# A change to a kernel

A Trainium2 kernel in raw Bass. Each change is traced through the code before it is run; then its result is given, and at the end why.

## The inputs

From the reference program:

~~~python
D_MODEL = 1024
BATCH = 1
SEQ = 1024
DEPTH = 2
GRID_W = 64
CTX_LEN = 256
D_MIX = D_MODEL
CONV_WIDTH = D_MIX // 4
CONV_KERNEL = 31
ATTN_WIDTH = D_MIX // 2
ATTN_HEAD_DIM = 64
ATTN_HEADS = ATTN_WIDTH // ATTN_HEAD_DIM
ATTN_KV_HEADS = 2
ATTN_GROUP = ATTN_HEADS // ATTN_KV_HEADS
ATTN_WINDOW = 128
ATTN_BLOCK = 128
ROPE_THETA = 10000.0
GLA_WIDTH = D_MIX - CONV_WIDTH - ATTN_WIDTH
GLA_HEADS = 4
GLA_DV = GLA_WIDTH // GLA_HEADS
GLA_DK = GLA_DV // 2
GLA_LOW_RANK = 16
GLA_TAU = 16.0
GLA_CHUNK = 64
NORM_EPS = 1e-6
NEG_INF = -1e30
F32 = jnp.float32
IN_COLUMNS = (
    ('a_val', CONV_WIDTH), ('a_glu', CONV_WIDTH), ('a_gate', CONV_WIDTH),
    ('b_q', ATTN_WIDTH), ('b_k', ATTN_KV_HEADS * ATTN_HEAD_DIM), ('b_v', ATTN_KV_HEADS * ATTN_HEAD_DIM), ('b_gate', ATTN_WIDTH),
    ('c_q', GLA_HEADS * GLA_DK), ('c_k', GLA_HEADS * GLA_DK), ('c_v', GLA_WIDTH),
    ('c_lr_f', GLA_LOW_RANK), ('c_lr_b', GLA_LOW_RANK), ('c_gate', GLA_WIDTH),
)
CHUNK = 64
def setup_inputs(seed=0):
    out = dict(first_inputs(seed))
    for name, value in second_inputs(seed + 1).items():
        if name != "x":
            out[name + "_2"] = value
    return out
def setup_inputs(seed=0):
    import zlib
    import numpy as np
    out = dict(_drawn_inputs(seed))
    spreads = {}
    factors = {'norm1_g_2': 4.268,
     'a_vnorm_g_2': 24.273,
     'a_bs_2': 7.157,
     'b_scale_2': 5.646,
     'c_norm_g_2': 8.0,
     'norm2_g_2': 5.067,
     'conv_b_2': 8.0}
    for name, (base, spread) in spreads.items():
        noise = np.random.default_rng([zlib.crc32(name.encode()), seed]).standard_normal(out[name].shape)
        drawn = base * np.exp(spread * noise) if base else spread * noise
        out[name] = jnp.asarray(drawn.astype(out[name].dtype))
    for name, factor in factors.items():
        out[name] = (out[name] * factor).astype(out[name].dtype)
    return out
~~~

## The kernel

This version passes the check below. Parts that the changes do not touch are left out, as marked.

~~~python
import numpy as np
import concourse.bass as bass
from concourse import mybir
from concourse.alu_op_type import AluOpType as ALU
F32 = mybir.dt.float32
F32R = mybir.dt.float32r
ACT = mybir.ActivationFunctionType
AX = mybir.AxisListType.X
P = 128
D = 1024
DT = D // P
S, C = 1024, 256
T = S + C
CH_ALL = [(0, 512), (512, 512), (1024, 256)]
CH_LAT = CH_ALL[:2]
NBLK = S // P
# ... lines 17 to 20 left out
EPS = 1e-6
GD = 32
IN1 = ["glu0", "val0", "glu1", "val1", "gate0", "gate1", "bk", "bv",
       "q0", "bg0", "q1", "bg1", "q2", "bg2", "q3", "bg3",
       "lr", "cq", "ck", "cv0", "cv1", "cg0", "cg1"]
# ... lines 26 to 32 stand in the diff
NV2 = 200
NRAW, NSPL = 3, 3
def stream():
    seq = []
    for l in range(2):
        for i, n in enumerate(IN1):
            seq.append(("in1", l, i, 8, CH_ALL if l == 0 or n in KV1 else CH_LAT))
        for d in range(DT):
            seq.append(("out1", l, d, 8, CH_ALL if l == 0 else CH_LAT))
    for l in range(2):
        for i, n in enumerate(IN2):
# ... lines 44 to 55 stand in the diff
FIRST_CHUNK = np.cumsum([0] + [len(e[4]) for e in SEQ]).tolist()
def masks():
# ... lines 58 to 67 left out
    parts = [("ident", np.eye(P)), ("rot", rot), ("ones", np.full((P, P), 1.0 / D)),
# ... lines 69 to 112 left out
def two_mixers(nc, xT, cT, w_mod, w_in1, w_out1, w_up, vec1, vec2, vec3, sinks, gla_up,
# ... lines 114 to 124 left out
    w_hi = put("w_hi", 2 * 1024, F32R)
    w_lo = put("w_lo", 2 * 1024, F32R)
# ... lines 127 to 129 left out
    v3 = put("v3", 16)
    nsink = put("nsink", 16)
    mod = put("mod", 2 * 48)
# ... lines 133 to 137 left out
    x2 = x_[:, 0:DT * S].rearrange("p (j t) -> p j t", t=S)
# ... lines 139 to 142 left out
    h_hi = h_hi_[:, :].rearrange("p (j t) -> p j t", t=T)
    h_lo = h_lo_[:, :].rearrange("p (j t) -> p j t", t=T)
# ... lines 145 to 149 left out
    h2_hi = h2_hi_[:, :].rearrange("p (j t) -> p j t", t=S)
    h2_lo = h2_lo_[:, :].rearrange("p (j t) -> p j t", t=S)
# ... lines 152 to 172 left out
    n_t, n_h, n_sq = [a.take(T) for _ in range(2)], [a.take(T) for _ in range(2)], [a.take(T) for _ in range(2)]
    n_rs = a.take(T)
# ... lines 175 to 208 left out
    m_t, m_h, m_sq = [a.take(S) for _ in range(2)], [a.take(S) for _ in range(2)], [a.take(S) for _ in range(2)]
    m_rs = a.take(S)
# ... lines 211 to 221 left out
    re_kz = [a.take(S) for _ in range(2)]
    re_v, re_vz_ = a.take(S), a.take(2 * S)
    re_vz = re_vz_.rearrange("p (t g e) -> p t g e", g=2, e=P)
# ... lines 225 to 231 stand in the diff
    ff_up = [a.take(S + 2) for _ in range(4)]
    ff_c = [a.take(S) for _ in range(2)]
    psum = [nc.alloc_psum_tensor(f"bank{i}", [P, 512], F32) for i in range(8)]
    scratch = [nc.dram_tensor(f"residual{i}", [P, DT, S], F32, kind="Internal").ap() for i in range(3)]
# ... lines 236 to 242 stand in the diff
        kv_clear raw_ready rot_ready cosm_ready rope_ready kz_ready vt_ready vn_ready vz_ready
        sc_ready sca_copied scm_ready nmax_ready exp_ready p_ready pt_ready pt0_copied pt1_copied o_ready mixa_ready
# ... lines 245 to 252 left out
    sem = {n: nc.alloc_semaphore(n) for n in names}
# ... lines 254 to 259 left out
    ATT = [[(j, n, g) for j in range(4) for n in range(NTT if l == 0 else NBLK) for g in range(2)] for l in layers]
    ATT0 = [0, len(ATT[0])]
    def near(n):
        lo, hi = (max(n - 1, 0), min(n + 2, NBLK)) if n < NBLK else (0, 0)
# ... lines 264 to 266 left out
    def proj_index(l, name):
        return INDEX[("in1", l, IN1.index(name))]
    def psum_of(q):
        return psum[q % 3]
    with block:
        @block.sync
        def _(sp):
            def load_weights(g):
                kind, l, i, nk, _ = SEQ[g]
                if g >= 2:
                    sp.wait_ge(sem["w_split"], g - 1)
                src = {"in1": w_in1, "out1": w_out1, "in2": w_in2, "out2": w_out2, "up": w_ffn}.get(kind)
                if kind == "down":
                    grp, d = i
                    f0, f1 = GROUPS[grp]
                    src = w_down[l, d, :, f0 * P:f1 * P]
                else:
                    src = src[l, i]
                sp.dma_start(raw[:, (g % 2) * 1024:(g % 2) * 1024 + nk * P], src)\
                  .then_inc(sem[f"raw_in{g % 2}"], 16)
# ... lines 287 to 316 left out
                sp.wait_ge(sem["lo_ready"], 8 * (l + 1))
# ... lines 318 to 331 left out
            if not upto or upto[0] == "two":
                sp.wait_ge(sem["fin_ready"], 8)
                sp.dma_start(scratch[1], x2).then_inc(sem["store1"], 16)
                sp.dma_start(cst2, const[:, NC1:NC1 + 2048]).then_inc(sem["m_tables"], 16)
                for l in layers:
                    for i, name in enumerate(IN2):
                        if name == "sv0":
                            sp.wait_ge(sem["h_ready"], 8 * (3 + 2 * l))
# ... lines 340 to 349 left out
                    sp.wait_ge(sem["lo_ready"], 16 + 8 * (l + 1))
# ... lines 351 to 354 left out
                    for d in range(DT):
                        load_weights(INDEX[("out2", l, d)])
# ... lines 357 to 368 stand in the diff
                if not upto:
                    for j in range(DT):
                        sp.wait_ge(sem["fin_ready"], 8 + j + 1)
                        sp.dma_start(out[:, j], x2[:, j]).then_inc(sem["out_done"], 16)
# ... lines 373 to 384 left out
        @block.tensor
# ... lines 386 to 392 stand in the diff
                for ci, (t0, n) in enumerate(chunks):
                    q = FIRST_CHUNK[g] + ci
                    if q >= 3:
                        pe.wait_ge(sem[f"acc_free{q % 3}"], q // 3)
# ... lines 397 to 405 stand in the diff
                    n = 24 * l + m
                    pe.wait_ge(sem[f"wm_in{n % 4}"], 16 * (n // 4 + 1))
                    for kt in range(8):
# ... lines 409 to 411 left out
            def mean_square(n, chunks, sq=n_sq):
                for j in range(DT):
                    pe.wait_ge(sem["sq_ready"], 8 * n + j + 1)
                    for ci, (t0, w) in enumerate(chunks):
                        last = mm(psum[3 + ci][:, 0:w], k("ones"), sq[j % 2][:, t0:t0 + w], start=j == 0, stop=j == 7)
                    last.then_inc(sem["sq_used"], 1)
            pe.wait_ge(sem["cond_silu"], 1)
# ... lines 419 to 426 stand in the diff
                for j in range(2):
                    pe.wait_ge(sem["conv_ready"], 2 * l + j + 1)
                    for ci, (t0, w) in enumerate(chunks):
# ... lines 430 to 453 left out
                def scores(i):
                    j, n, g = ATT[l][i]
                    lo, hi, _ = near(n)
                    if ATT0[l] + i > 0:
                        pe.wait_ge(sem["sca_copied"], ATT0[l] + i)
                        pe.wait_ge(sem["scm_ready"], ATT0[l] + i)
                    q = at_q[:, n * P:(n + 1) * P]
                    last = mm(psum[3][:, 0:C], q, at_kz[g][:, S:T], start=True, stop=True)
# ... lines 462 to 480 stand in the diff
                        pe.wait_ge(sem["mixa_ready"], s // 2)
                    for c, kt in enumerate(keys):
                        last = mm(psum[7][:, 0:P], at_vz[:, kt, g, :], at_pt[i % 2][:, c * P:(c + 1) * P],
                                  start=g == 0 and c == 0, stop=g == 1 and c == len(keys) - 1)
                    last.then_inc(sem["o_ready"], 1)
                pe.wait_ge(sem["kz_ready"], l + 1)
                pe.wait_ge(sem["vz_ready"], l + 1)
                per = len(ATT[l]) // 4
                for j in range(4):
                    project(proj_index(l, f"q{j}"), h_hi, h_lo)
                    rotate(5 * l + 1 + j)
                    project(proj_index(l, f"bg{j}"), h_hi, h_lo)
                    pe.wait_ge(sem["rope_ready"], 5 * l + 2 + j)
# ... lines 494 to 503 stand in the diff
                pe.wait_ge(sem["proj_in"], l + 1)
                outs = l == 0
                for n, t in enumerate(GORD):
                    gt = NTT * l + n
                    ts = slice(t * P, (t + 1) * P)
# ... lines 509 to 513 left out
                    mm(psum[3][:, 0:256], gl_lr[:, ts], gl_up, start=True, stop=True).then_inc(sem["z_ready"], 1)
                    nc.tensor.transpose(psum[4][:, 0:P], x[:, 6, ts], ident)
                    nc.tensor.transpose(psum[4][:, P:2 * P], x[:, 7, ts], ident)
                    nc.tensor.transpose(psum[4][:, 2 * P:3 * P], gl_k[:, ts], ident).then_inc(sem["vk_ready"], 1)
# ... lines 518 to 530 left out
                    if full:
                        for h in range(4):
                            hs = slice(h * P, (h + 1) * P)
# ... lines 534 to 572 left out
                for j in range(2):
                    for ci, (t0, w) in enumerate(chunks):
                        m = m0 + j * len(chunks) + ci
                        pe.wait_ge(sem["gsq_ready"], m + 1)
# ... lines 577 to 584 stand in the diff
                if upto and upto[0] == "layer" and upto[1] == l:
                    return
            mean_square(2, CH_LAT, m_sq)
# ... lines 588 to 595 stand in the diff
                    for j in range(2):
# ... lines 597 to 616 left out
                for j in range(4):
# ... lines 618 to 641 left out
                    for hf in range(2):
# ... lines 643 to 645 left out
                        for g in range(2):
                            for n in range(4):
                                sl = slice((4 * hf + n) * P, (4 * hf + n + 1) * P)
# ... lines 649 to 664 left out
                        mm(psum[5][:, :], k("ones64"), ys, start=True, stop=True).then_inc(sem["re_mean"], 1)
                        pe.wait_ge(sem["re_sq_ready"], m + 1)
                        mm(psum[6][:, :], k("ones64"), re_sq, start=True, stop=True).then_inc(sem["re_var"], 1)
# ... lines 668 to 685 stand in the diff
            A = nc.scalar.activation
            steps = [0]
            def link(ins):
                steps[0] += 1
                ins.then_inc(sem["act_step"], 1)
                act.wait_ge(sem["act_step"], steps[0])
            def norm(n, xs, width, sq, rs, chunks):
                for j in range(DT):
                    if j >= 2 or n:
                        act.wait_ge(sem["sq_used"], 8 * n + j - 1 if j >= 2 else 8 * n)
# ... lines 696 to 712 stand in the diff
            for l in layers:
                if l:
                    act.wait_ge(sem["res_ready"], 8 * l)
# ... lines 716 to 723 stand in the diff
                    for ci, (t0, w) in enumerate(SEQ[g][4]):
                        q = FIRST_CHUNK[g] + ci
                        act.wait_ge(sem["acc_ready"], q + 1)
                        link(A(out_of(t0, w), psum_of(q)[:, 0:w], func, scale=scale))
                        act.sem_inc(sem[f"acc_free{q % 3}"], 1)
                act.wait_ge(sem["h_ready"], 8 * (l + 1))
                for j in range(2):
# ... lines 731 to 733 left out
                    for ci, (t0, w) in enumerate(SEQ[g][4]):
                        q = FIRST_CHUNK[g] + ci
                        act.wait_ge(sem["acc_ready"], q + 1)
                        link(A(cv_sig[:, t0:t0 + w], psum_of(q)[:, 0:w], ACT.Sigmoid))
                        act.sem_inc(sem[f"acc_free{q % 3}"], 1)
# ... lines 739 to 743 left out
                        act.wait_ge(sem["acc_ready"], q + 1)
# ... lines 745 to 747 left out
                end = chunks[-1][0] + chunks[-1][1]
# ... lines 749 to 757 left out
                for j in range(2):
                    act.wait_ge(sem["cn_ready"], 2 * l + j + 1)
                    A(cv_u[j][:, 0:end], cv_a[j][:, 0:end], ACT.Silu, scale=v1[:, l * NV1 + V1["ln_w"] + j:l * NV1 + V1["ln_w"] + j + 1],
                      bias=v1[:, l * NV1 + V1["ln_b"] + j:l * NV1 + V1["ln_b"] + j + 1]).then_inc(sem["csilu_ready"], 1)
# ... lines 762 to 774 left out
                per = len(ATT[l]) // 4
# ... lines 776 to 782 left out
                def exponentials(i):
                    j, n, g = ATT[l][i]
                    s = ATT0[l] + i
                    lo, hi, _ = near(n)
# ... lines 787 to 794 left out
                def copy_turned(i):
                    s = ATT0[l] + i
                    j, n, g = ATT[l][i]
                    lo, hi, _ = near(n)
# ... lines 799 to 802 left out
                    A(at_pt[i % 2][:, 0:m], psum[5][:, 0:m], ACT.Copy).then_inc(sem["pt0_copied"], 1)
# ... lines 804 to 845 left out
                for j in range(2):
                    for ci, (t0, w) in enumerate(chunks):
# ... lines 848 to 853 left out
                        A(gl_sq[:, 0:w], x[:, 6 + j, t0:t0 + w], ACT.Square).then_inc(sem["gsq_ready"], 1)
                        act.wait_ge(sem["gms_ready"], m + 1)
                        A(gl_rs[:, 0:w], psum[4][:, 0:w], ACT.Sqrt, bias=EPS).then_inc(sem["gsd_ready"], 1)
                if upto and upto[0] == "in" and upto[1] == l:
                    return
                end = chunks[-1][0] + chunks[-1][1]
                act.wait_ge(sem["gmix_ready"], 2 * (c0 + len(chunks)))
                for j in range(DT):
                    A(h_hi[:, j, 0:end], x[:, j, 0:end], ACT.Copy).then_inc(sem["hi_ready"], 1)
                if upto and upto[0] == "layer" and upto[1] == l:
                    return
            def evacuate2(g, dst, func, scale=1.0):
                for ci, (t0, w) in enumerate(SEQ[g][4]):
                    q = FIRST_CHUNK[g] + ci
                    act.wait_ge(sem["acc_ready"], q + 1)
                    link(A(dst[:, t0:t0 + w], psum_of(q)[:, 0:w], func, scale=scale))
                    act.sem_inc(sem[f"acc_free{q % 3}"], 1)
# ... lines 871 to 879 stand in the diff
            for l in layers:
                w2 = lambda name, i: v2[:, l * NV2 + V2[name] + i:l * NV2 + V2[name] + i + 1]
# ... lines 882 to 888 stand in the diff
                    act.sem_inc(sem["sg_ready"], 1)
                for j in range(2):
                    evacuate2(INDEX[("in2", l, 2 + j)], x2[:, j], ACT.Gelu_apprx_tanh)
# ... lines 892 to 897 left out
                A(sg_col, sg_col, ACT.Sqrt, bias=EPS, scale=1.0 / 256).then_inc(sem["sg_col_ready"], 1)
# ... lines 899 to 905 left out
                for j in range(4):
# ... lines 907 to 926 left out
                    for hf in range(2):
# ... lines 928 to 930 left out
                        A(ys, psum[7][:, :], ACT.Copy).then_inc(sem["re_ycopied"], 1)
                        act.wait_ge(sem["re_cent"], m + 1)
                        A(re_sq, ys, ACT.Square).then_inc(sem["re_sq_ready"], 1)
# ... lines 934 to 936 left out
                        A(re_rs, psum[6][:, :], ACT.Sqrt, bias=EPS).then_inc(sem["re_sd"], 1)
# ... lines 938 to 940 left out
                for j in range(DT):
# ... lines 942 to 948 stand in the diff
                    n = NF * l + f
                    if f >= 2:
                        act.wait_ge(sem["ff_conv"], n - 1)
                    for m in range(2):
                        evacuate2(INDEX[("up", l, 2 * f + m)], ff_up[2 * (f % 2) + m][:, 2:], ACT.Copy)
                    act.sem_inc(sem["ff_up_ready"], 1)
# ... lines 955 to 968 stand in the diff
            final(7, 8, 8)
        @block.vector
        def _(dve):
            V = nc.vector
            steps = [0]
            def link(ins):
# ... lines 975 to 988 stand in the diff
                b = v1[:, l * NV1 + V1["b_mod"]:l * NV1 + V1["b_mod"] + 24].unsqueeze(2).broadcast_to([P, 24, 2])
                link(V.tensor_tensor(m, psum[7][:, 0:48].rearrange("p (m r) -> p m r", r=2), b, ALU.add))
                V.tensor_scalar(mod[:, 48 * l + 16:48 * l + 32], mod[:, 48 * l + 16:48 * l + 32], 1.0, None, ALU.add)\
                 .then_inc(sem["mod_ready"], 1)
            dve.wait_ge(sem["params_in"], 112)
            dve.wait_ge(sem["x_in"], 16)
# ... lines 995 to 1001 stand in the diff
                dve.wait_ge(sem["h_ready"], 8 * (l + 1))
# ... lines 1003 to 1007 left out
                for j in range(2):
                    g = proj_index(l, f"val{j}")
                    nq = len(SEQ[g][4])
                    for ci, (t0, w) in enumerate(SEQ[g][4]):
                        q = FIRST_CHUNK[g] + ci
                        dve.wait_ge(sem["glu_ready"], GLU0[l] + j * nq + ci + 1)
                        dve.wait_ge(sem["acc_ready"], q + 1)
                        off = PAD + t0 if t0 < S else 3 * PAD + t0
                        link(V.tensor_tensor(cv_u[j][:, off:off + w], psum_of(q)[:, 0:w], cv_sig[:, t0:t0 + w], ALU.mult))
                        dve.sem_inc(sem[f"acc_free{q % 3}"], 1)
# ... lines 1018 to 1024 left out
                                ins = V.tensor_scalar(dst, src, vl("conv_w", 31 * j), vl("conv_b", j), ALU.mult, ALU.add)
                            else:
                                ins = V.scalar_tensor_tensor(dst, src, vl("conv_w", 31 * j + i), dst, ALU.mult, ALU.add)
# ... lines 1028 to 1046 left out
                def rope(n, ctx):
                    dve.wait_ge(sem["rot_ready"], n + 1)
                    dve.wait_ge(sem["cosm_ready"], n + 1)
                    for ci in range(2):
                        sl = slice(ci * 512, (ci + 1) * 512)
# ... lines 1052 to 1059 left out
                per = len(ATT[l]) // 4
                def front(i):
                    j, n, g = ATT[l][i]
                    s = ATT0[l] + i
                    lo, hi, m0 = near(n)
# ... lines 1065 to 1095 left out
                        V.tensor_copy(at_pt[i % 2][:, 512:wd], psum[6][:, 0:wd - 512]).then_inc(sem["pt1_copied"], 1)
                    else:
                        dve.sem_inc(sem["pt1_copied"], 1)
# ... lines 1099 to 1165 left out
                for n, t in enumerate(BORD):
                    gt = NTT * l + n
                    ts = slice(t * P, (t + 1) * P)
# ... lines 1169 to 1184 left out
                for j in range(2):
                    for ci, (t0, w) in enumerate(chunks):
# ... lines 1187 to 1189 left out
                        xs = x[:, 6 + j, t0:t0 + w]
                        link(V.tensor_tensor(xs, xs, gl_rs[:, 0:w], ALU.mult))
                        dve.sem_inc(sem["grn_ready"], 1)
                        V.scalar_tensor_tensor(xs, xs, vl("norm", j), gl_g[j][:, t0:t0 + w], ALU.mult, ALU.mult)\
# ... lines 1194 to 1197 left out
                for j in range(DT):
                    dve.wait_ge(sem["hi_ready"], 8 * l + j + 1)
                    V.tensor_tensor(h_lo[:, j, 0:end], x[:, j, 0:end], h_hi[:, j, 0:end].bitcast(F32), ALU.subtract)\
                     .then_inc(sem["lo_ready"], 1)
                for d in range(DT):
# ... lines 1203 to 1205 left out
                    for ci, (t0, w) in enumerate(SEQ[g][4]):
                        q = FIRST_CHUNK[g] + ci
                        c = 48 * l + 2 * (16 + d) + (t0 >= S)
                        dve.wait_ge(sem["acc_ready"], q + 1)
                        link(V.scalar_tensor_tensor(x[:, d, t0:t0 + w], psum_of(q)[:, 0:w], mod[:, c:c + 1],
                                                    xold1[n % 2][:, t0:t0 + w], ALU.mult, ALU.add))
                        dve.sem_inc(sem[f"acc_free{q % 3}"], 1)
                    dve.sem_inc(sem["res_ready"], 1)
                if l == 0:
# ... lines 1215 to 1224 stand in the diff
                link(V.memset(sg_ws.rearrange("p (h t) -> p h t", t=P)[64:P, :, 0:64], 0.0))
                for b in po_x + po_s:
# ... lines 1227 to 1234 left out
                for j in range(2):
                    dve.wait_ge(sem["sg_sum"], 2 * l + j + 1)
                    for hf in range(2):
# ... lines 1238 to 1240 left out
                        xs = x2[:, j, hf * 512:(hf + 1) * 512]
# ... lines 1242 to 1260 left out
                for j in range(4):
                    r = 4 * l + j
                    for m, dst in enumerate((re_q, re_k)):
                        dve.wait_ge(sem["re_rot"], 2 * r + m + 1)
                        dve.wait_ge(sem["re_cos"], 2 * r + m + 1)
                        for ci in range(2):
                            sl = slice(ci * 512, (ci + 1) * 512)
# ... lines 1268 to 1287 left out
                    for hf in range(2):
# ... lines 1289 to 1304 left out
                        xs = x2[:, 4 + j, hf * 512:(hf + 1) * 512]
# ... lines 1306 to 1309 left out
                for j in range(DT):
                    dve.wait_ge(sem["hi_ready"], 16 + 8 * l + j + 1)
                    V.tensor_tensor(h2_lo[:, j], x2[:, j], h2_hi[:, j].bitcast(F32), ALU.subtract).then_inc(sem["lo_ready"], 1)
                for d in range(DT):
# ... lines 1314 to 1316 left out
                    for ci, (t0, w) in enumerate(SEQ[g][4]):
                        q = FIRST_CHUNK[g] + ci
                        dve.wait_ge(sem["acc_ready"], q + 1)
# ... lines 1320 to 1360 stand in the diff
            steps = [0]
            def link(ins):
                steps[0] += 1
                ins.then_inc(sem["pool_step"], 1)
                pool.wait_ge(sem["pool_step"], steps[0])
            def split_weights(g):
                kind, l, i, nk, _ = SEQ[g]
                o = (g % 2) * 1024
                sl = slice(o, o + nk * P)
                pool.wait_ge(sem[f"raw_in{g % 2}"], 16 * (g // 2 + 1))
                if g >= 2:
                    pool.wait_ge(sem["acc_ready"], FIRST_CHUNK[g - 1])
# ... lines 1373 to 1386 stand in the diff
                pool.wait_ge(sem["mixc_ready"], 2 * (l + 1))
                link(G.memset(at_kz[0][HD:P, :], 0.0))
                link(G.memset(at_kz[1][0:HD, :], 0.0))
# ... lines 1390 to 1416 left out
                for d in range(DT):
                    split_weights(INDEX[("out1", l, d)])
# ... lines 1419 to 1425 stand in the diff
                pool.wait_ge(sem["sg_mixed"], 2 * (l + 1))
                link(G.memset(re_kz[0][HD:P, :], 0.0))
# ... lines 1428 to 1431 left out
                for j in range(4):
# ... lines 1433 to 1447 left out
                    split_weights(INDEX[("in2", l, IN2.index(f"g{j}"))])
                if upto and upto[1] == l:
# ... lines 1450 to 1456 stand in the diff
                        split_weights(INDEX[("up", l, 2 * f + 1)])
                    for d in range(DT):
                        split_weights(INDEX[("down", l, (g, d))])
_NAMES = ["xT", "cT", "w_mod", "w_in1", "w_out1", "w_up", "vec1", "vec2", "vec3", "sinks", "gla_up",
          "w_in2", "w_out2", "w_ffn", "w_down", "a_ws", "a_bs", "b_w", "const", "rope1", "rope2"]
def lay_out(v):
    f = lambda a: np.ascontiguousarray(a, dtype=np.float32)
# ... lines 1464 to 1483 left out
    per = lambda a: np.asarray(a).reshape(a.shape[:-1] + (-1, P))
# ... lines 1485 to 1488 left out
    up = np.zeros((2, P, 256), np.float32)
# ... lines 1490 to 1530 left out
~~~

## The check

Each version is built for the chip and then run in the instruction-level simulator with its race detector on. The run must end, and the outputs must be finite and agree with the reference within bounds. A version can fail by a data race, a semaphore race, a deadlock, NaN or inf, wrong values, a read of memory that it has not written, or a refusal by the build. The simulator fills memory that was never written with NaN and refuses most reads of bytes that still belong to an earlier tile.

## Change 1, to the kernel above

~~~diff
--- before.py
+++ after.py
@@ -26,7 +26,9 @@
 KV1 = {"bk", "bv", "lr", "ck", "cv0", "cv1"}
 IN2 = ["sv0", "sv1", "su0", "su1", "x0", "x1"] + [f"{a}{j}" for j in range(4) for a in "qkvg"]
 NF = 22
-GROUPS = [(0, 5), (5, 10), (10, 14), (14, 18), (18, 22)]
+GROUPS = [(0, 4), (4, 8), (8, 12), (12, 16), (16, 19), (19, 22)]
+NG = 5
+AFTER = {min(f1, NF - 1): g for g, (f0, f1) in enumerate(GROUPS)}
 V1 = dict(conv_w=0, conv_b=62, ln_w=64, ln_b=66, norm=68, b_mod=70)
 NV1 = 94
 V2 = dict(g1=0, vn=8, bs=10, cn=12, g2=16, conv_w=24, conv_b=156)
@@ -44,12 +46,13 @@
             seq.append(("in2", l, i, 8, CH_LAT))
         for d in range(DT):
             seq.append(("out2", l, d, 8, CH_LAT))
-        for g, (f0, f1) in enumerate(GROUPS):
-            for f in range(f0, f1):
-                seq.append(("up", l, 2 * f, 8, CH_LAT))
-                seq.append(("up", l, 2 * f + 1, 8, CH_LAT))
-            for d in range(DT):
-                seq.append(("down", l, (g, d), f1 - f0, CH_LAT))
+        for f in range(NF):
+            seq.append(("up", l, 2 * f, 8, CH_LAT))
+            seq.append(("up", l, 2 * f + 1, 8, CH_LAT))
+            if f in AFTER:
+                g = AFTER[f]
+                for d in range(DT):
+                    seq.append(("down", l, (g, d), GROUPS[g][1] - GROUPS[g][0], CH_LAT))
     return seq
 SEQ = stream()
 INDEX = {e[:3]: g for g, e in enumerate(SEQ)}
@@ -225,7 +228,7 @@
     re_kd, re_qd, re_y, re_tmp = a.take(S), a.take(S), a.take(S), a.take(512)
     re_a, re_u = a.take(S), a.take(S)
     re_sq, re_rs = a.take(512), a.take(512)
-    g_n = max(f1 - f0 for f0, f1 in GROUPS)
+    g_n = NG
     g_hi = put("g_hi", g_n * S, F32R, where=work2)[:, :].rearrange("p (f t) -> p f t", t=S)
     g_lo = put("g_lo", g_n * S, F32R, where=work2 + g_n * S * 4)[:, :].rearrange("p (f t) -> p f t", t=S)
     a = Area(wk2, 2 * g_n * S, n2)
@@ -236,7 +239,7 @@
     names = """raw_in0 raw_in1 params_in x_in cond_in wm_in0 wm_in1 wm_in2 wm_in3 rope_in up_in
         w_split acc_ready acc_free0 acc_free1 acc_free2
         cond_silu mod_sum mod_ready wm_used
-        sq_ready sq_used ms_ready rs_ready t_ready hf_ready h_ready
+        sq_ready sq_used ms_ready rs_ready t_ready hhi_ready h_ready
         act_step dve_step pool_step
         glu_ready u_ready conv_ready mean_ready cent_ready csq_ready var_ready csd_ready cn_ready csilu_ready
         gate_ready mixc_ready pads_clear
@@ -357,12 +360,11 @@
                         if d >= 2:
                             sp.wait_ge(sem["res_ready"], 16 + 16 * l + d - 1)
                         sp.dma_start(xold2[d % 2], scratch[1 + l][:, d]).then_inc(sem[f"xold_in{d % 2}"], 16)
-                    for g, (f0, f1) in enumerate(GROUPS):
-                        for f in range(f0, f1):
-                            load_weights(INDEX[("up", l, 2 * f)])
-                            load_weights(INDEX[("up", l, 2 * f + 1)])
-                        for d in range(DT):
-                            load_weights(INDEX[("down", l, (g, d))])
+                    for f in range(NF):
+                        load_weights(INDEX[("up", l, 2 * f)])
+                        load_weights(INDEX[("up", l, 2 * f + 1)])
+                        for d in range(DT if f in AFTER else 0):
+                            load_weights(INDEX[("down", l, (AFTER[f], d))])
                     if l == 0:
                         sp.wait_ge(sem["res_ready"], 32)
                         sp.dma_start(scratch[2], x2).then_inc(sem["store2"], 16)
@@ -386,7 +388,25 @@
         def _(pe):
             mm = nc.tensor.matmul
             ident = k("ident")
-            def project(g, hi, lo):
+            def project_as_ready(g, hi, lo, ready, before):
+                _, _, _, nk, chunks = SEQ[g]
+                pe.wait_ge(sem["w_split"], g + 1)
+                wh, wl = w_hi[:, (g % 2) * 1024:], w_lo[:, (g % 2) * 1024:]
+                for ci in range(len(chunks)):
+                    q = FIRST_CHUNK[g] + ci
+                    if q >= 3:
+                        pe.wait_ge(sem[f"acc_free{q % 3}"], q // 3)
+                for kt in range(nk):
+                    ws = slice(kt * P, (kt + 1) * P)
+                    pe.wait_ge(sem[ready], before + kt + 1)
+                    for ci, (t0, n) in enumerate(chunks):
+                        o = psum_of(FIRST_CHUNK[g] + ci)[:, 0:n]
+                        mm(o, wh[:, ws], hi[:, kt, t0:t0 + n], start=kt == 0, stop=False)
+                        mm(o, wh[:, ws], lo[:, kt, t0:t0 + n], start=False, stop=False)
+                        last = mm(o, wl[:, ws], hi[:, kt, t0:t0 + n], start=False, stop=kt == nk - 1)
+                        if kt == nk - 1:
+                            last.then_inc(sem["acc_ready"], 1)
+            def project(g, hi, lo, f0=None):
                 _, _, _, nk, chunks = SEQ[g]
                 pe.wait_ge(sem["w_split"], g + 1)
                 wh, wl = w_hi[:, (g % 2) * 1024:], w_lo[:, (g % 2) * 1024:]
@@ -397,9 +417,10 @@
                     o = psum_of(q)[:, 0:n]
                     for kt in range(nk):
                         ws = slice(kt * P, (kt + 1) * P)
-                        mm(o, wh[:, ws], hi[:, kt, t0:t0 + n], start=kt == 0, stop=False)
-                        mm(o, wh[:, ws], lo[:, kt, t0:t0 + n], start=False, stop=False)
-                        last = mm(o, wl[:, ws], hi[:, kt, t0:t0 + n], start=False, stop=kt == nk - 1)
+                        at_ = kt if f0 is None else (f0 + kt) % NG
+                        mm(o, wh[:, ws], hi[:, at_, t0:t0 + n], start=kt == 0, stop=False)
+                        mm(o, wh[:, ws], lo[:, at_, t0:t0 + n], start=False, stop=False)
+                        last = mm(o, wl[:, ws], hi[:, at_, t0:t0 + n], start=False, stop=kt == nk - 1)
                     last.then_inc(sem["acc_ready"], 1)
             def modulation(l):
                 for m in range(24):
@@ -419,8 +440,8 @@
             modulation(0)
             for l in layers:
                 mean_square(l, CH_ALL)
-                pe.wait_ge(sem["h_ready"], 8 * (l + 1))
-                for name in IN1[:6]:
+                project_as_ready(proj_index(l, IN1[0]), h_hi, h_lo, "h_ready", 8 * l)
+                for name in IN1[1:6]:
                     project(proj_index(l, name), h_hi, h_lo)
                 chunks = CH_OUT[l]
                 c0 = chunk_count(l)
@@ -462,19 +483,18 @@
                     if hi > lo:
                         last = mm(psum[4][:, 0:(hi - lo) * P], q, at_kz[g][:, lo * P:hi * P], start=True, stop=True)
                     last.then_inc(sem["sc_ready"], 1)
-                def weigh(i):
+                def weigh(i, end):
                     j, n, g = ATT[l][i]
                     lo, hi, _ = near(n)
                     s = ATT0[l] + i
                     keys = [8, 9] + list(range(lo, hi))
                     pe.wait_ge(sem["p_ready"], s + 1)
-                    if s > 0:
-                        pe.wait_ge(sem["pt0_copied"], s)
-                        pe.wait_ge(sem["pt1_copied"], s)
                     for c in range(len(keys)):
                         last = nc.tensor.transpose(psum[5 + c // 4][:, (c % 4) * P:(c % 4 + 1) * P],
                                                    at_s[i % 2][:, c * P:(c + 1) * P], ident)
                     last.then_inc(sem["pt_ready"], 1)
+                    if i + 2 < end:
+                        scores(i + 2)
                     pe.wait_ge(sem["pt0_copied"], s + 1)
                     pe.wait_ge(sem["pt1_copied"], s + 1)
                     if g == 0 and s > 0:
@@ -494,10 +514,9 @@
                     if l == 0:
                         pe.wait_ge(sem["raw_ready"], 5 * l + 2 + j)
                     scores(j * per)
+                    scores(j * per + 1)
                     for i in range(j * per, (j + 1) * per):
-                        if i + 1 < (j + 1) * per:
-                            scores(i + 1)
-                        weigh(i)
+                        weigh(i, (j + 1) * per)
                 for name in IN1[16:]:
                     project(proj_index(l, name), h_hi, h_lo)
                 pe.wait_ge(sem["up_in"], 16 * (l + 1))
@@ -577,8 +596,8 @@
                         mm(psum[4][:, 0:w], k("ones64"), gl_sq[:, 0:w], start=True, stop=True).then_inc(sem["gms_ready"], 1)
                 if upto and upto[0] == "in" and upto[1] == l:
                     return
-                pe.wait_ge(sem["lo_ready"], 8 * (l + 1))
-                for d in range(DT):
+                project_as_ready(INDEX[("out1", l, 0)], h_hi, h_lo, "lo_ready", 8 * l)
+                for d in range(1, DT):
                     project(INDEX[("out1", l, d)], h_hi, h_lo)
                 if l == 0:
                     modulation(1)
@@ -588,8 +607,8 @@
             for l in layers:
                 mean_square(3 + 2 * l, CH_LAT, m_sq)
                 nh = 8 * (3 + 2 * l)
-                pe.wait_ge(sem["h_ready"], nh)
-                for i in range(6):
+                project_as_ready(INDEX[("in2", l, 0)], h2_hi, h2_lo, "h_ready", nh - 8)
+                for i in range(1, 6):
                     project(INDEX[("in2", l, i)], h2_hi, h2_lo)
                 pe.wait_ge(sem["sg_ready"], 2 * l + 2)
                 for t in range(NBLK):
@@ -668,18 +687,22 @@
                     pe.wait_ge(sem["re_mixed"], 2 * r + 2)
                 if upto and upto[1] == l:
                     return
-                pe.wait_ge(sem["lo_ready"], 16 + 8 * (l + 1))
-                for d in range(DT):
+                project_as_ready(INDEX[("out2", l, 0)], h2_hi, h2_lo, "lo_ready", 16 + 8 * l)
+                for d in range(1, DT):
                     project(INDEX[("out2", l, d)], h2_hi, h2_lo)
                 mean_square(4 + 2 * l, CH_LAT, m_sq)
-                pe.wait_ge(sem["h_ready"], nh + 8)
-                for g, (f0, f1) in enumerate(GROUPS):
-                    for f in range(f0, f1):
+                for f in range(NF):
+                    if f == 0:
+                        project_as_ready(INDEX[("up", l, 0)], h2_hi, h2_lo, "h_ready", nh)
+                    else:
                         project(INDEX[("up", l, 2 * f)], h2_hi, h2_lo)
-                        project(INDEX[("up", l, 2 * f + 1)], h2_hi, h2_lo)
-                    pe.wait_ge(sem["g_ready"], NF * l + f1)
-                    for d in range(DT):
-                        project(INDEX[("down", l, (g, d))], g_hi, g_lo)
+                    project(INDEX[("up", l, 2 * f + 1)], h2_hi, h2_lo)
+                    if f in AFTER:
+                        g = AFTER[f]
+                        f0, f1 = GROUPS[g]
+                        pe.wait_ge(sem["g_ready"], NF * l + f1)
+                        for d in range(DT):
+                            project(INDEX[("down", l, (g, d))], g_hi, g_lo, f0)
             mean_square(7, CH_LAT, m_sq)
         @block.scalar
         def _(act):
@@ -696,17 +719,16 @@
                     A(sq[j % 2][:, 0:width], xs[:, j, 0:width], ACT.Square).then_inc(sem["sq_ready"], 1)
                 act.wait_ge(sem["sq_used"], 8 * n + 8)
                 for ci, (t0, w) in enumerate(chunks):
-                    last = A(rs[:, t0:t0 + w], psum[3 + ci][:, 0:w], ACT.Sqrt, bias=EPS)
-                last.then_inc(sem["ms_ready"], 1)
-            def scaled(n, nh, ts, hs, width, ci_list, scale, shift):
+                    last = A(rs[:, t0:t0 + w], psum[3 + ci][:, 0:w], ACT.Ln, bias=EPS)
+                link(last)
+                end = chunks[-1][0] + chunks[-1][1]
+                A(rs[:, 0:end], rs[:, 0:end], ACT.Exp, scale=-0.5).then_inc(sem["ms_ready"], 1)
+            def rounded(n, nh, ts, hi, parts, shift):
                 for j in range(DT):
                     act.wait_ge(sem["t_ready"], 8 * n + j + 1)
-                    if nh or j >= 2:
-                        act.wait_ge(sem["h_ready"], 8 * nh + j - 1)
-                    for (t0, w, r) in ci_list:
-                        last = A(hs[j % 2][:, t0:t0 + w], ts[j % 2][:, t0:t0 + w], ACT.Identity,
-                                 bias=shift(j, r), scale=scale(j, r))
-                    last.then_inc(sem["hf_ready"], 1)
+                    for t0, w, r in parts:
+                        last = A(hi[:, j, t0:t0 + w], ts[j % 2][:, t0:t0 + w], ACT.Identity, bias=shift(j, r))
+                    last.then_inc(sem["hhi_ready"], 1)
             act.wait_ge(sem["params_in"], 112)
             A(csil[:, :], craw[:, :], ACT.Silu).then_inc(sem["cond_silu"], 1)
             act.wait_ge(sem["x_in"], 16)
@@ -716,8 +738,7 @@
                 norm(l, x, T, n_sq, n_rs, CH_ALL)
                 act.wait_ge(sem["mod_ready"], l + 1)
                 ml = lambda kind, j, r: mod[:, 48 * l + 2 * (8 * kind + j) + r:48 * l + 2 * (8 * kind + j) + r + 1]
-                scaled(l, l, n_t, n_h, T, [(0, S, 0), (S, C, 1)],
-                       lambda j, r: ml(1, j, r), lambda j, r: ml(0, j, r))
+                rounded(l, l, n_t, h_hi, [(0, S, 0), (S, C, 1)], lambda j, r: ml(0, j, r))
                 chunks = CH_OUT[l]
                 c0 = chunk_count(l)
                 def evacuate(g, out_of, func, scale=1.0):
@@ -871,9 +892,7 @@
             def final(n, base, c0):
                 for j in range(DT):
                     act.wait_ge(sem["t_ready"], 8 * n + j + 1)
-                    link(A(x2[:, j], m_t[j % 2], ACT.Copy, scale=v3[:, c0 + j:c0 + j + 1]))
-                    act.sem_inc(sem["fin_ready"], 1)
-                    act.sem_inc(sem["hf_ready"], 1)
+                    A(x2[:, j], m_t[j % 2], ACT.Copy).then_inc(sem["fin_ready"], 1)
             act.wait_ge(sem["res_ready"], 16)
             norm(2, x, S, m_sq, m_rs, CH_LAT)
             final(2, 0, 0)
@@ -882,7 +901,7 @@
                 if l:
                     act.wait_ge(sem["res_ready"], 32)
                 norm(3 + 2 * l, x2, S, m_sq, m_rs, CH_LAT)
-                scaled(3 + 2 * l, 2 + 2 * l, m_t, m_h, S, [(0, S, 0)], lambda j, r: w2("g1", j), lambda j, r: 0.0)
+                rounded(3 + 2 * l, 2 + 2 * l, m_t, h2_hi, [(0, S, 0)], lambda j, r: 0.0)
                 act.wait_ge(sem["h_ready"], 8 * (3 + 2 * l))
                 for j in range(2):
                     evacuate2(INDEX[("in2", l, j)], sg_v[j], ACT.Gelu_apprx_tanh)
@@ -942,7 +961,7 @@
                     A(h2_hi[:, j], x2[:, j], ACT.Copy).then_inc(sem["hi_ready"], 1)
                 act.wait_ge(sem["res_ready"], 24 + 16 * l)
                 norm(4 + 2 * l, x2, S, m_sq, m_rs, CH_LAT)
-                scaled(4 + 2 * l, 3 + 2 * l, m_t, m_h, S, [(0, S, 0)], lambda j, r: w2("g2", j), lambda j, r: 0.0)
+                rounded(4 + 2 * l, 3 + 2 * l, m_t, h2_hi, [(0, S, 0)], lambda j, r: 0.0)
                 act.wait_ge(sem["h_ready"], 8 * (4 + 2 * l))
                 act.wait_ge(sem["ff_pads"], l + 1)
                 def up(f):
@@ -955,14 +974,13 @@
                 up(0)
                 for f in range(NF):
                     n = NF * l + f
-                    if f + 1 < NF and not any(f + 1 == f0 for f0, _ in GROUPS):
+                    if f + 1 < NF and f not in AFTER:
                         up(f + 1)
                     act.wait_ge(sem["ff_conv"], n + 1)
                     A(ff_c[0], ff_c[0], ACT.Silu).then_inc(sem["ff_gated"], 1)
                     act.wait_ge(sem["ff_prod"], n + 1)
-                    fi = f - max(f0 for f0, _ in GROUPS if f0 <= f)
-                    A(g_hi[:, fi], ff_c[1], ACT.Copy).then_inc(sem["ff_hi"], 1)
-                    if f + 1 < NF and any(f + 1 == f0 for f0, _ in GROUPS):
+                    A(g_hi[:, f % NG], ff_c[1], ACT.Copy).then_inc(sem["ff_hi"], 1)
+                    if f + 1 < NF and f in AFTER:
                         up(f + 1)
             act.wait_ge(sem["res_ready"], 48)
             norm(7, x2, S, m_sq, m_rs, CH_LAT)
@@ -975,14 +993,26 @@
                 steps[0] += 1
                 ins.then_inc(sem["dve_step"], 1)
                 dve.wait_ge(sem["dve_step"], steps[0])
-            def norm(n, xs, width, ts, rs):
+            def norm(n, nh, xs, ts, rs, parts, scale, hi=None, lo=None, shift=None):
                 dve.wait_ge(sem["ms_ready"], n + 1)
-                link(V.reciprocal(rs[:, 0:width], rs[:, 0:width]))
+                def rest(j):
+                    dve.wait_ge(sem["hhi_ready"], 8 * nh + j + 1)
+                    for t0, w, r in parts:
+                        sl = slice(t0, t0 + w)
+                        last = V.scalar_tensor_tensor(lo[:, j, sl], ts[j % 2][:, sl], shift(j, r), hi[:, j, sl].bitcast(F32),
+                                                      ALU.add, ALU.subtract)
+                    last.then_inc(sem["h_ready"], 1)
                 for j in range(DT):
-                    if j >= 2:
-                        dve.wait_ge(sem["hf_ready"], 8 * n + j - 1)
-                    V.tensor_tensor(ts[j % 2][:, 0:width], xs[:, j, 0:width], rs[:, 0:width], ALU.mult)\
-                     .then_inc(sem["t_ready"], 1)
+                    if j >= 2 and hi is None:
+                        dve.wait_ge(sem["fin_ready"], 8 * (n == 7) + j - 1)
+                    for t0, w, r in parts:
+                        sl = slice(t0, t0 + w)
+                        last = V.scalar_tensor_tensor(ts[j % 2][:, sl], xs[:, j, sl], scale(j, r), rs[:, sl], ALU.mult, ALU.mult)
+                    last.then_inc(sem["t_ready"], 1)
+                    if hi is not None and j:
+                        rest(j - 1)
+                if hi is not None:
+                    rest(DT - 1)
             def modulation(l):
                 dve.wait_ge(sem["wm_used"], 24 * (l + 1))
                 m = mod[:, 48 * l:48 * (l + 1)].rearrange("p (m r) -> p m r", r=2)
@@ -995,7 +1025,8 @@
             link(V.tensor_scalar(nsink[:, :], nsink[:, :], -1.0, None, ALU.mult))
             modulation(0)
             for l in layers:
-                norm(l, x, T, n_t, n_rs)
+                ml = lambda kind, j, r: mod[:, 48 * l + 2 * (8 * kind + j) + r:48 * l + 2 * (8 * kind + j) + r + 1]
+                norm(l, l, x, n_t, n_rs, [(0, S, 0), (S, C, 1)], lambda j, r: ml(1, j, r), h_hi, h_lo, lambda j, r: ml(0, j, r))
                 chunks = CH_OUT[l]
                 c0 = chunk_count(l)
                 end = chunks[-1][0] + chunks[-1][1]
@@ -1215,10 +1246,10 @@
                     modulation(1)
                 if upto and upto[0] == "layer" and upto[1] == l:
                     return
-            norm(2, x, S, m_t, m_rs)
+            norm(2, None, x, m_t, m_rs, [(0, S, 0)], lambda j, r: v3[:, j:j + 1])
             for l in layers:
                 w2 = lambda name, i: v2[:, l * NV2 + V2[name] + i:l * NV2 + V2[name] + i + 1]
-                norm(3 + 2 * l, x2, S, m_t, m_rs)
+                norm(3 + 2 * l, 2 + 2 * l, x2, m_t, m_rs, [(0, S, 0)], lambda j, r: w2("g1", j), h2_hi, h2_lo, lambda j, r: 0.0)
                 dve.wait_ge(sem["h_ready"], 8 * (3 + 2 * l))
                 dve.wait_ge(sem["m_tables"], 16 + 48 * (l + 1))
                 link(V.memset(sg_vz_, 0.0))
@@ -1320,41 +1351,38 @@
                         link(V.tensor_tensor(x2[:, d, t0:t0 + w], psum_of(q)[:, 0:w], xold2[n % 2][:, t0:t0 + w], ALU.add))
                         dve.sem_inc(sem[f"acc_free{q % 3}"], 1)
                     dve.sem_inc(sem["res_ready"], 1)
-                norm(4 + 2 * l, x2, S, m_t, m_rs)
+                norm(4 + 2 * l, 3 + 2 * l, x2, m_t, m_rs, [(0, S, 0)], lambda j, r: w2("g2", j), h2_hi, h2_lo, lambda j, r: 0.0)
                 dve.wait_ge(sem["h_ready"], 8 * (4 + 2 * l))
                 for b in ff_up:
                     link(V.memset(b[:, 0:2], 0.0))
                 dve.sem_inc(sem["ff_pads"], 1)
-                for gi, (f0, f1) in enumerate(GROUPS):
-                    for f in range(f0, f1):
-                        n = NF * l + f
-                        dve.wait_ge(sem["ff_up_ready"], n + 1)
-                        if f:
-                            dve.wait_ge(sem["ff_hi"], n)
-                        for m in range(2):
-                            u, c, wi = ff_up[2 * (f % 2) + m], ff_c[m], 22 * m + f
-                            link(V.tensor_scalar(c, u[:, 2:], w2("conv_w", 88 + wi), w2("conv_b", wi), ALU.mult, ALU.add))
-                            link(V.scalar_tensor_tensor(c, u[:, 1:S + 1], w2("conv_w", 44 + wi), c, ALU.mult, ALU.add))
-                            link(V.scalar_tensor_tensor(c, u[:, 0:S], w2("conv_w", wi), c, ALU.mult, ALU.add))
-                        dve.sem_inc(sem["ff_conv"], 1)
-                        dve.wait_ge(sem["ff_gated"], n + 1)
-                        if f == f0 and gi:
-                            dve.wait_ge(sem["acc_ready"], FIRST_CHUNK[INDEX[("down", l, (gi - 1, DT - 1))] + 1])
-                        link(V.tensor_tensor(ff_c[1], ff_c[1], ff_c[0], ALU.mult))
-                        dve.sem_inc(sem["ff_prod"], 1)
-                        dve.wait_ge(sem["ff_hi"], n + 1)
-                        link(V.tensor_tensor(g_lo[:, f - f0], ff_c[1], g_hi[:, f - f0].bitcast(F32), ALU.subtract))
-                        dve.sem_inc(sem["g_ready"], 1)
-                    for d in range(DT):
-                        g = INDEX[("down", l, (gi, d))]
+                for f in range(NF):
+                    n = NF * l + f
+                    dve.wait_ge(sem["ff_up_ready"], n + 1)
+                    if f:
+                        dve.wait_ge(sem["ff_hi"], n)
+                    for m in range(2):
+                        u, c, wi = ff_up[2 * (f % 2) + m], ff_c[m], 22 * m + f
+                        link(V.tensor_scalar(c, u[:, 2:], w2("conv_w", 88 + wi), w2("conv_b", wi), ALU.mult, ALU.add))
+                        link(V.scalar_tensor_tensor(c, u[:, 1:S + 1], w2("conv_w", 44 + wi), c, ALU.mult, ALU.add))
+                        link(V.scalar_tensor_tensor(c, u[:, 0:S], w2("conv_w", wi), c, ALU.mult, ALU.add))
+                    dve.sem_inc(sem["ff_conv"], 1)
+                    dve.wait_ge(sem["ff_gated"], n + 1)
+                    link(V.tensor_tensor(ff_c[1], ff_c[1], ff_c[0], ALU.mult))
+                    dve.sem_inc(sem["ff_prod"], 1)
+                    dve.wait_ge(sem["ff_hi"], n + 1)
+                    link(V.tensor_tensor(g_lo[:, f % NG], ff_c[1], g_hi[:, f % NG].bitcast(F32), ALU.subtract))
+                    dve.sem_inc(sem["g_ready"], 1)
+                    for d in range(DT if f in AFTER else 0):
+                        g = INDEX[("down", l, (AFTER[f], d))]
                         for ci, (t0, w) in enumerate(SEQ[g][4]):
                             q = FIRST_CHUNK[g] + ci
                             dve.wait_ge(sem["acc_ready"], q + 1)
                             link(V.tensor_tensor(x2[:, d, t0:t0 + w], psum_of(q)[:, 0:w], x2[:, d, t0:t0 + w], ALU.add))
                             dve.sem_inc(sem[f"acc_free{q % 3}"], 1)
-                        if gi == len(GROUPS) - 1:
+                        if f == NF - 1:
                             dve.sem_inc(sem["res_ready"], 1)
-            norm(7, x2, S, m_t, m_rs)
+            norm(7, None, x2, m_t, m_rs, [(0, S, 0)], lambda j, r: v3[:, 8 + j:9 + j])
         @block.gpsimd
         def _(pool):
             G = nc.gpsimd
@@ -1373,14 +1401,7 @@
                 link(G.tensor_copy(w_hi[:, sl], raw[:, sl]))
                 link(G.tensor_tensor(w_lo[:, sl], raw[:, sl], w_hi[:, sl].bitcast(F32), ALU.subtract))
                 pool.sem_inc(sem["w_split"], 1)
-            def split_h(n, hs, hi, lo, width):
-                for j in range(DT):
-                    pool.wait_ge(sem["hf_ready"], 8 * n + j + 1)
-                    link(G.tensor_copy(hi[:, j, 0:width], hs[j % 2][:, 0:width]))
-                    link(G.tensor_tensor(lo[:, j, 0:width], hs[j % 2][:, 0:width], hi[:, j, 0:width].bitcast(F32), ALU.subtract))
-                    pool.sem_inc(sem["h_ready"], 1)
             for l in layers:
-                split_h(l, n_h, h_hi, h_lo, T)
                 for i in range(6):
                     split_weights(proj_index(l, IN1[i]))
                 split_weights(proj_index(l, "bk"))
@@ -1419,7 +1440,6 @@
                 if upto and upto[0] == "layer" and upto[1] == l:
                     return
             for l in layers:
-                split_h(3 + 2 * l, m_h, h2_hi, h2_lo, S)
                 for i in range(6):
                     split_weights(INDEX[("in2", l, i)])
                 pool.wait_ge(sem["po_mixed"], 2 * (l + 1))
@@ -1450,7 +1470,6 @@
                     return
                 for d in range(DT):
                     split_weights(INDEX[("out2", l, d)])
-                split_h(4 + 2 * l, m_h, h2_hi, h2_lo, S)
                 for g, (f0, f1) in enumerate(GROUPS):
                     for f in range(f0, f1):
                         split_weights(INDEX[("up", l, 2 * f)])
~~~

### Trace

1. The diff, in order.
- `GROUPS` becomes six groups, with `NG = 5` and `AFTER = {min(f1, 21): g}`, which is {4:0, 8:1, 12:2, 16:3, 19:4, 21:5}.
- `stream()` emits up pairs f = 0..21, with the down entries of `AFTER[f]` behind up f.
- `g_n = NG`. The name `hf_ready` becomes `hhi_ready`.
- SP: the weight loads follow the new order.
- PE: `project_as_ready` is new, `project` gains a ring index `(f0 + kt) % NG`, `weigh` issues `scores(i + 2)`, and the feed-forward loop goes by f.
- ACT: Sqrt becomes Ln then Exp, `rounded` writes `h_hi` or `h2_hi`, `final` becomes a plain Copy, and `g_hi` is indexed `f % NG`.
- DVE: `norm` scales and writes the lo parts, and the feed-forward loop goes by f.
- Pool: `split_h` and its three calls go. The feed-forward split loop stands as context.

2. Ring reuse. Group 0 holds f = 0..3 in slots 0..3, and f = 4 takes slot 4. f = 5 takes slot 0, which down 0 reads. ACT writes `g_hi[:, 0]` after `ff_prod` for f = 5. DVE raises that only after its f = 4 trip, whose `dve.wait_ge(sem["acc_ready"], q + 1)` covers all eight down columns. In the middle, group 3 holds slots 2, 3, 4, 0. f = 16 takes slot 1, last used by f = 11 of group 2, which is drained after f = 12. At the end group 5 holds f = 19, 20, 21 in slots 4, 0, 1, and slot 1 (f = 16) is drained after f = 19. Those waits close the reuse. The buffers keep their size, since the old maximum was 5.

3. Norm buffers. Could DVE at j = 2 overwrite `ts[0]` while ACT reads it? `rest(0)` ran at j = 1 and waited for `hhi_ready` 8nh + 1, which ACT raises after reading. `rest` reads DVE's own `ts`, ordered through `t_ready`, ACT and `hhi_ready`. The nh values are 0, 1, then 2, 3 and 4, 5, so `h_ready` counts 8 per norm, matching PE's bases 8l, `nh - 8` and `nh`. `final` keeps `fin_ready` at 8 per call, and norm 7 waits from 8 + j - 1. These counts hold.

4. The scale operand. DVE's first `scalar_tensor_tensor` of norm 0 reads `mod[:, 16 + 2j + r]`. `modulation(0)` ends with the `+1.0` write to `mod[:, 16:32]`, which raises `mod_ready` and has no `link`. DVE then waits only for `ms_ready`. Does that imply the write? ACT raises `ms_ready` before its own `mod_ready` wait, and PE's `mean_square` depends on no DVE result. So no semaphore orders this read after write on one engine. The Trainium skill, in "VectorE: DVE Perf Modes", states that the DRAIN does not make such a read safe. In time a whole mean square of matmuls normally lies between the two, so stale bytes are unlikely. Whether the detector reports it is open, so it stays a possible data race.

5. Ln and Exp. `link(last)` follows the last Ln chunk. The earlier Ln instructions precede it on the same engine, whose queue the skill calls strict FIFO. Exp with scale -0.5 gives the reciprocal root, and `bias=EPS` keeps the argument positive. The removed DVE reciprocal is accounted for. `V.scalar_tensor_tensor` takes SBUF operands and `[P, 1]` scalars or 0.0, all legal.

6. Attention. `weigh(i)` lost its leading `pt0_copied` and `pt1_copied` waits, but `weigh(i - 1)` waited for `s + 1`, which is this trip's s. `scores(i + 2)` waits for `sca_copied` and `scm_ready` of `i + 1`, so bank 3 and bank 4 are drained. The loops that drive `front` and `exponentials` are left out, so their order cannot be followed.

7. `project_as_ready`. With three chunks it waits, once `q >= 3`, for all three `acc_free` semaphores and keeps three groups open in three different banks, each started by its own `start=kt == 0`. A `first_mm` clears one bank only, as the PSUM skill page says, so the groups do not disturb each other.

8. Weight stream in the feed-forward part. Let G be the index of `("up", 0, 0)`. In the new `SEQ`, up f = 0..3 is G..G+7, up f = 4 is G+8 and G+9, and down 0 is G+10..G+17. SP loads in that order. PE and DVE also follow it.

9. Pool is different. Its context line is still `for g, (f0, f1) in enumerate(GROUPS):`, with `for f in range(f0, f1):` splitting both ups, then `for d in range(DT): split_weights(INDEX[("down", l, (g, d))])`. With (0, 4) it splits G..G+7, and next calls `split_weights(G+10)`, skipping G+8 and G+9.

10. Values at that point. `w_split` has one increment for each entry through G+7, so it is G+8. SP's `load_weights(G+8)` needs `w_split >= G+7` and goes. `load_weights(G+9)` needs G+8 and goes. `load_weights(G+10)` needs G+9 and stops. Pool's call needs `raw_in{(G+10)%2} >= 16 * ((G+10)//2 + 1)`. The load of G+8, of the same parity, brings it to only `16 * ((G+8)//2 + 1)`, which is 16 short. The missing 16 can come only from the load at which SP stands.

11. Could another engine release it? Only `split_weights` raises `w_split`. PE at G+8 needs `w_split >= G+9` and also stops. ACT's `up(4)` waits for PE's `acc_ready`, and DVE follows ACT. SP waits for Pool and Pool waits for SP, with no timing that avoids it.

12. Weighing. The ring, the norm counts and the bank use close. The unlinked `mod` read comes earlier in the program but is only a possible report. The cycle between SP and Pool at the first down group of layer 0 is certain on every schedule. The forecast is that the run stops there in a deadlock, with the race on `mod` as the alternative.

Verdict before the run: it deadlocks (chance of passing: 2 in 100).

### Result

The version failed with a data race.

~~~text
RaceCondition: Single-core race (core 0)
READ(mod_57) without proper synchronization with prior op WRITE(mod_57) which is DVE instruction #3, but this READ is only synchronized with DVE instructions through #2.
Prior Instruction I-23997 : DVE TensorScalarPtr wait:S[dve_step]>=2 out=[dt.float32@mod_57_set+16:[[96, 128], [1, 16]]] in=[dt.float32@mod_57_set+16:[[96, 128], [1, 16]], 1] op0=AluOpType.add reverse0=False op1=AluOpType.bypass reverse1=False apply_transpose=False is_tensor_scalar_addr=False is_scalar_tensor_tensor=False is_tensor_tensor_scan=False negate_second_output=False  update:S[mod_ready]++1
Current Instruction I-23999 : DVE TensorScalarPtr wait:S[ms_ready]>=1 out=[dt.float32@wk1_65_set:[[13374, 128], [1, 1024]]] in=[dt.float32@x_60_set:[[10240, 128], [1, 1024]], dt.float32@mod_57_set+16:[[96, 128], [1, 1]], dt.float32@wk1_65_set+7680:[[13374, 128], [1, 1024]]] op0=AluOpType.mult reverse0=False op1=AluOpType.mult reverse1=False apply_transpose=False is_tensor_scalar_addr=False is_scalar_tensor_tensor=True is_tensor_tensor_scan=False negate_second_output=False 
~~~

## Trying a fix

Step 4 found it: I-23997, DVE instruction #3, is the unlinked add to `mod`, and I-23999 reads it having waited only for `ms_ready` >= 1. DVE must wait for `mod_ready`, in both layers. Steps 9 to 11 name a second fault, Pool's old split order, mended too.

~~~diff
--- before.py
+++ after.py
@@ -1027,4 +1027,5 @@
             for l in layers:
                 ml = lambda kind, j, r: mod[:, 48 * l + 2 * (8 * kind + j) + r:48 * l + 2 * (8 * kind + j) + r + 1]
+                dve.wait_ge(sem["mod_ready"], l + 1)
                 norm(l, l, x, n_t, n_rs, [(0, S, 0), (S, C, 1)], lambda j, r: ml(1, j, r), h_hi, h_lo, lambda j, r: ml(0, j, r))
                 chunks = CH_OUT[l]
@@ -1471,10 +1472,9 @@
                 for d in range(DT):
                     split_weights(INDEX[("out2", l, d)])
-                for g, (f0, f1) in enumerate(GROUPS):
-                    for f in range(f0, f1):
-                        split_weights(INDEX[("up", l, 2 * f)])
-                        split_weights(INDEX[("up", l, 2 * f + 1)])
-                    for d in range(DT):
-                        split_weights(INDEX[("down", l, (g, d))])
+                for f in range(NF):
+                    split_weights(INDEX[("up", l, 2 * f)])
+                    split_weights(INDEX[("up", l, 2 * f + 1)])
+                    for d in range(DT if f in AFTER else 0):
+                        split_weights(INDEX[("down", l, (AFTER[f], d))])
 _NAMES = ["xT", "cT", "w_mod", "w_in1", "w_out1", "w_up", "vec1", "vec2", "vec3", "sinks", "gla_up",
           "w_in2", "w_out2", "w_ffn", "w_down", "a_ws", "a_bs", "b_w", "const", "rope1", "rope2"]
~~~

The add itself raises `mod_ready` to l + 1, so the new wait orders every scale read after it and cannot block, since `modulation(l)` stands earlier on DVE. Pool now splits in the order of `SEQ`, so G+8 and G+9 precede G+10 and the cycle is gone. What remains are hidden faults: DVE rewrites `ts[0]` after its own unwaited read, `final` lost its link, and the attention loops are left out. The printed counts close, so a pass is likelier than not. Chance of passing: 77 in 100.

The patched version failed with a data race.

~~~text
RaceCondition: Single-core race (core 0)
WRITE(wk1_65) without proper synchronization with prior op READ(wk1_65) which is DVE instruction #8, but this WRITE is only synchronized with DVE instructions through #5.
Prior Instruction I-24005 : DVE TensorScalarPtr wait:S[hhi_ready]>=1 out=[dt.float32r@h_lo_62_set:[[10240, 128], [1, 1024]]] in=[dt.float32@wk1_65_set:[[13374, 128], [1, 1024]], dt.float32@mod_57_set:[[96, 128], [1, 1]], dt.float32@h_hi_61_set:[[10240, 128], [1, 1024]]] op0=AluOpType.add reverse0=False op1=AluOpType.subtract reverse1=False apply_transpose=False is_tensor_scalar_addr=False is_scalar_tensor_tensor=True is_tensor_tensor_scan=False negate_second_output=False 
[cut]
~~~

### A second try, on top of the first

The `mod` race is gone, and a race it hid now shows. DVE instruction #3 is the add to `mod`; #4 and #5 write `ts[0]`, #6 and #7 write `ts[1]`, and #8 and #9 are `rest(0)`, which reads `ts[0]`. I-24005 is #8, with its wait `hhi_ready` >= 1, which orders DVE only through #5. The message is cut before its current instruction; by the code it is the write of `ts[0]` at j = 2. The change waits there only where `hi is None`. Step 3 ordered ACT's read but not DVE's own. A repair must await the completion of `rest(j - 2)`, whose last instruction brings `h_ready` to 8 * nh + j - 1. Putting it in `norm` mends all rounded norms, while the final ones have no `rest`.

~~~diff
--- before.py
+++ after.py
@@ -1004,4 +1004,6 @@
                     last.then_inc(sem["h_ready"], 1)
                 for j in range(DT):
+                    if j >= 2 and hi is not None:
+                        dve.wait_ge(sem["h_ready"], 8 * nh + j - 1)
                     if j >= 2 and hi is None:
                         dve.wait_ge(sem["fin_ready"], 8 * (n == 7) + j - 1)
~~~

At j = 2 the wait asks for 8 * nh + 1, which `rest(0)` supplied one trip earlier; at j = 7 it asks for 8 * nh + 6, from `rest(5)`. So it never blocks, and it covers both parts. Between norms DVE already waits for all eight. ACT's unlinked `final` copies are ordered by `t_ready` and `sq_used` before they are read. The left-out attention loops and the numerical effect of Ln and Exp remain as risks. Chance of passing: 77 in 100.

The patched version passed the check.

The run passes with all three hunks together. It confirms that both reported races are gone, but tests no hunk alone and was not made on a chip. The Pool hunk removes a cycle shown only by the trace. The patch cures the races and keeps the whole change. It gives up letting DVE start a `ts` write before its own `rest(j - 2)` has completed. The `mod` write could instead be awaited inside `modulation`.

## Why change 1 failed

The rule is in the message and in the skill page on DVE perf modes: queue order and DRAIN do not make a same-engine read-after-write safe. Before the change ACT applied this scale after waiting for `mod_ready`, and `norm` on DVE did not read `mod`.

The second run shows the detector's rule for a write after a read between two DVE compute instructions: it too needs a wait or an explicit drain that shows the read complete. Before the change, DVE's `norm` did not read `ts`. The evidence for this second race is the detector's report; no run shows harm from it on a chip.

Chip harm from the `mod` read is unclear. PE runs `modulation(0)` before `mean_square`, so the write normally has a whole mean square to land. The page measured stale reads between consecutive DVE ops with no semaphore between them. Here the two are consecutive DVE compute ops with a wait on `ms_ready` between them, and nothing guarantees that gap.

The trace in hindsight. Step 4 found the exact pair, then left it at "Whether the detector reports it is open", and step 12 ranked it under the deadlock. That used likely timing to judge a detector that follows recorded synchronization. The code showed the answer: dependent DVE ops such as the preceding add stand in `link(...)`, the `+1.0` write does not, and in norm 0 `ms_ready` depends on no DVE result. The read is also in the first norm, long before the feed-forward part.

Steps 8 to 11 hold: Pool's old loop asks for G+10 after G+7 and stops with SP. That deadlock was not run: the run of change 1 stopped earlier, and both tries mend Pool's order. The patched version walks `for f in range(NF)` on Pool and does not have it.

Against DVE's write to `ts[0]` at j = 2, step 3 tested only ACT's read. It did not test `rest(0)`'s read against that write, and no completion wait stood between those two. The second run reported that read, and the patched version adds the `h_ready` wait there.

To carry over. When a change moves the use of a parameter to the engine that wrote it, check before the first read for a wait that implies that the write has completed. When it moves the last read of a reused buffer to the engine that writes it, check before the next write for a wait that implies that the read has completed. Rank such an unordered pair by its place in the program, not by how long the gap probably is.
